# Two-layer token step: attention, gated linear recurrence, feed-forward blocks, final norm

A Trainium2 kernel in Tile, and a series of changes to it. Each change is traced through the code, then its result is given.

Weights arrive in column blocks by DMA into `raw` and are split by `unit` into a rounded high part and a low part, so that each product is three TensorE matmuls accumulated in one PSUM bank. ScalarE or a GpSimd DMA makes the high part, VectorE the low part. The "lru" phase runs a software pipeline over the eight column blocks, with scans on VectorE; `lru_end` finishes block 7 in pieces while `project_halves` in "ffn1" starts the output projection on blocks 0 to 6. Tile derives the semaphores from the accesses to each tile, and `issue_after` adds order inside one engine. Tags such as `raw`, `whi`, `wlo`, `whx` and `wlx` have three slots each, and a slot comes free once every access to its tile is done.

## The inputs

The reference program's inputs, by name, type and shape:

~~~text
x_prompt: float32 [1, 128, 1024]
x_sample: float32 [1, 512, 1024]
c: float32 [1, 1024]
cache_k: float32 [1, 1, 256, 16, 64]
cache_v: float32 [1, 1, 256, 16, 64]
state_h: float32 [1, 1, 2, 1024]
c_ctx: float32 [1024]
norm_g: float32 [2, 2, 1024]
w_mod: float32 [2, 1024, 6144]
b_mod: float32 [2, 6144]
attn_w_qkv: float32 [1, 1024, 3072]
attn_w_o: float32 [1, 1024, 1024]
attn_rpb: float32 [1, 16, 15, 31]
lru_w_in: float32 [1, 1024, 2048]
lru_conv_w: float32 [1, 4, 1024]
lru_conv_b: float32 [1, 1024]
lru_w_a: float32 [1, 2, 8, 128, 128]
lru_b_a: float32 [1, 2, 1024]
lru_w_i: float32 [1, 2, 8, 128, 128]
lru_b_i: float32 [1, 2, 1024]
lru_lam: float32 [1, 2, 1024]
lru_w_out: float32 [1, 1024, 1024]
ffn_w_gu: float32 [2, 1024, 5632]
ffn_w_down: float32 [2, 2816, 1024]
final_g: float32 [1024]
~~~

## The kernel

This version passes the check below. Parts that the changes do not touch are left out, as marked.

~~~python
from contextlib import ExitStack, contextmanager, nullcontext
import numpy as np
import concourse.bass as bass
import concourse.tile as tile
from concourse import mybir
from concourse.masks import make_identity
F32 = mybir.dt.float32
F32R = mybir.dt.float32r
AF = mybir.ActivationFunctionType
ALU = mybir.AluOpType
AX = mybir.AxisListType
P = 128
D = 1024
KT = D // P
NLAT = 512
NTOK = 640
PITCH = 656
NT = NTOK // P
CH = ((0, 320), (320, 640))
CHL = ((0, 384), (384, 640))
CHB = ((320, 642), (0, 320))
ROWS = 8
NH = 16
HD = 64
FF = 2816
NF = FF // P
PAST = 256
EPS = 1e-6
NEG = -1e30
VW = 256
LW = 643
NLT = 10
C0 = 515
LATPR = (slice(0, 512), slice(C0, LW))
FG = (1, 1, 1)
MODS = ((0, 2), (0, 4), (0, 3), (0, 5), (1, 1), (1, 0), (1, 4), (1, 3), (1, 2), (1, 5))
NB = 2
KH = KT // 2
HT = NTOK // 2
HB = KH * HT
DEH = 6
PLAIN = 3
CHN = (3, 3, 4, 4, 4, 4)
COLS = ["ng00", "ng01", "ng10", "ng11", "cw0", "cw1", "cw2", "cw3", "cb",
        "ba0", "ba1", "bi0", "bi1", "lam0", "lam1", "h0", "h1", "bsh", "bsc", "fg"] + [f"bm{l}{j}" for l, j in MODS]
CI = {n: i for i, n in enumerate(COLS)}
def _lay(inp):
    g = {k: np.asarray(v) for k, v in inp.items()}
    def colmajor(v):
        return v.reshape(KT, P).T
# ... lines 51 to 58 left out
    def toeplitz(lo, hi, fill):
        e = np.full((NH, ROWS, 47, ROWS), fill, np.float32)
        for r in range(ROWS):
            e[:, r, lo + 23:hi + 24, :] = rpb[:, 7 - r:15 - r, lo + 15:hi + 16].transpose(0, 2, 1)
        return e
# ... lines 64 to 72 left out
    def tiles(w):
        return w.reshape(-1, P, w.shape[1] // P, P).transpose(2, 1, 0, 3)
# ... lines 75 to 97 left out
OUTS = {"y": (D, CHL[0][1]), "yt": (NTOK - CHL[0][1], D), "nk": (D, P), "nv": (P, D), "nh": (P, 2 * KT)}
def _outs(r):
    y = np.concatenate([r["y"].T, r["yt"]])
    ys = np.roll(y[:NLAT].reshape(64, ROWS, D), -8, axis=0).transpose(1, 0, 2)
    return (np.ascontiguousarray(y[NLAT:]).reshape(1, P, D), np.ascontiguousarray(ys).reshape(1, NLAT, D),
            np.ascontiguousarray(r["nk"].T).reshape(1, 1, P, NH, HD), r["nv"].reshape(1, 1, P, NH, HD),
            np.ascontiguousarray(r["nh"].reshape(P, 2, KT).transpose(1, 2, 0)).reshape(1, 1, 2, D))
def _pieces(t0, t1):
    return [(s, max(a, t0), min(b, t1)) for s, a, b in ((0, 0, NLAT), (1, NLAT, NTOK)) if max(a, t0) < min(b, t1)]
class _Step:
    def __init__(self, ctx, nc, tc, i, o):
        self.ctx, self.nc, self.tc, self.i, self.o = ctx, nc, tc, i, o
        self.main = ctx.enter_context(tc.tile_pool(name="main", bufs=1))
        self.psum = ctx.enter_context(tc.tile_pool(name="psg", bufs=3, space=bass.MemoryType.PSUM))
        self.n, self.ng, self.nu = 0, 0, 0
        self.anchor, self.pbufs, self.lastq, self.tail = None, {}, {}, []
    def nm(self, s):
        self.n += 1
        return f"{s}_{self.n}"
    def t(self, shape, dt, tag, bufs=1, pool=None):
        return (pool or self.main).tile(shape, dt, tag=tag, name=self.nm(tag), bufs=bufs)
    def ps(self, tag=None):
        tag = tag if tag in self.ptags else self.ptags[0]
        return self.pp.tile([P, 512], F32, tag=tag, name=self.nm(tag), bufs=self.pbufs[tag])
    def pg(self, mx=True):
        self.ng += 1
        if mx and self.share and "mx" in self.pbufs and self.ng % 5 in (1, 3):
            return self.ps("mx")
        return self.psum.tile([P, 512], F32, tag="mm", name=self.nm("mm"), bufs=3)
    @contextmanager
    def phase(self, name, **tags):
        with self.tc.tile_pool(name="ps" + name, bufs=1, space=bass.MemoryType.PSUM, reuse_waits="tile") as self.pp, \
                self.tc.tile_pool(name=name, bufs=1, reuse_waits="tile") as self.sb:
            self.wx, self.quota = [tags.pop(t, 0) for t in ("wx", "quota")]
            self.ptags, self.pbufs, self.share = list(tags), tags, True
            yield self.sb
    def big(self, dt=F32R, n=NTOK):
        return self.t([P, KT, PITCH], dt, "big", 4)[:, :, 0:n]
    def unit(self, src, slot=None, after=None, nx=3, cast=False):
        nc = self.nc
        _, a, b = src.shape
        raw = self.t([P, a, b], F32, "raw", 3)
        nc.sync.dma_start(raw, src)
        if slot is None:
            self.nu += 1
            slot = "x" if self.wx and self.nu % 2 == 0 else "m"
        if slot == "x":
            hi = self.t([P, a, b], F32R, "whx", nx, self.sb)
            lo = self.t([P, a, b], F32R, "wlx", nx, self.sb)
        else:
            hi = self.t([P, a, b], F32R, "whi", 3)
            lo = self.t([P, a, b], F32R, "wlo", 3)
        if cast or self.ptags == ["at"]:
            nc.gpsimd.dma_start(hi, src)
        else:
            nc.scalar.copy(hi, raw)
        with self.pin(after):
            self.low = nc.vector.tensor_tensor(lo, raw, hi.bitcast(F32), ALU.subtract).ins
        return hi, lo
    def two(self, src, x):
        nc = self.nc
        n = src.shape[2]
        raw = self.t([P, 2, n, P], F32, "raw", 3)
        nc.sync.dma_start(raw, src.rearrange("f p k m -> p f k m"))
        hi = self.t([P, 2, n, P], F32R, "whx" if x else "whi", 3, self.sb if x else None)
        lo = self.t([P, 2, n, P], F32R, "wlx" if x else "wlo", 3, self.sb if x else None)
        self.split(hi, lo, raw)
        return [(hi[:, j], lo[:, j]) for j in range(2)]
    def ws(self, w, xhi, xlo, evac, fill=1, ch=CH):
        u = self.unit(w)
        self.fill(fill)
        for t0, t1 in ch:
            ps = self.chunk(u, xhi, xlo, t0, t1)
            if t1 > NTOK:
                self.bias = self.t([P, 2], F32, "bias", 8)
                self.nc.scalar.copy(self.bias, ps[:, NTOK - t0:])
                t1 = NTOK
            evac(t0, slice(t0, t1), ps[:, 0:t1 - t0])
    def keep(self, ps, n):
        after = self.done
        for _ in range(n):
            with self.tc.issue_after(after):
                after = self.nc.tensor.matmul(ps[:, 0:P], self.ones, self.ident, start=True, stop=True).ins
    def pin(self, ins):
        return self.tc.issue_after(ins) if ins is not None else nullcontext()
    def chunk(self, u, xhi, xlo, t0, t1, mx=True, pins={}):
        ps = self.pg(mx)[:, :t1 - t0]
        self.some(u, xhi, xlo, t0, t1, ps, range(u[0].shape[1]), pins)
        return ps
    def some(self, u, xhi, xlo, t0, t1, ps, ks, pins={}):
        nc = self.nc
        hi, lo = u
        last = hi.shape[1] - 1
        s = slice(t0, t1)
        for k in ks:
            with self.pin(pins.get(k)):
                nc.tensor.matmul(ps, hi[:, k], xhi[:, k, s], start=(k == 0), stop=False)
            nc.tensor.matmul(ps, hi[:, k], xlo[:, k, s], start=False, stop=False)
            self.done = nc.tensor.matmul(ps, lo[:, k], xhi[:, k, s], start=False, stop=(k == last)).ins
    def ast(self, w, xhi, xlo, evac):
        nc = self.nc
        us = []
        for k in range(2):
            u = self.unit(w[k])
            us += [(u[0][:, j], u[1][:, j]) for j in range(4)]
        for tk in range(NT):
# ... lines 204 to 222 left out
    def mod_ss(self, l, j0, nsub):
        A = self.t([P, 2, KT], F32, f"A{l}{nsub}", 1)
# ... lines 225 to 227 left out
        B = self.t([P, 2, KT], F32, f"B{l}{nsub}", 1)
        yield from self.mod_cols(l, j0, B)
        self.AB[l, nsub, 1] = B
    def mod_gate(self, l, j):
        G = self.t([P, 2, KT], F32, f"G{l}{j}", 1)
        yield from self.mod_cols(l, j, G)
        self.gcols[l, j] = G
# ... lines 235 to 242 left out
    def fill(self, n):
        for _ in range(min(n, self.quota)):
            self.quota -= 1
            next(self.mods, None)
    def need(self, d, key):
        while key not in d:
            next(self.mods)
        return d[key]
    def fin_A(self, A, l, nsub):
        g = self.col(f"ng{l}{nsub}")
        for s in range(2):
            self.nc.vector.scalar_tensor_tensor(A[:, s], A[:, s], 1.0, g, ALU.add, ALU.mult)
    def col(self, n, f=None):
        c = CI[n] * KT
        return self.cols[:, c:c + KT] if f is None else self.cols[:, c + f:c + f + 1]
    def start(self, hi, lo, sp, big):
# ... lines 259 to 268 left out
        last = {}
        def order(engine, step, after=None):
            with ExitStack() as st:
                for ins in (last.get(engine), after):
# ... lines 273 to 276 left out
        def pe(*args, **kw):
            return order("PE", lambda: nc.tensor.matmul(*args, **kw))
        def dve(op, *args, **kw):
            return order("DVE", lambda: op(*args, **kw))
        def act(*args, **kw):
            return order("ACT", lambda: nc.scalar.activation(*args, **kw))
# ... lines 283 to 285 left out
        def request(k0):
            for j in range(2):
                for h in range(2):
                    w = self.t([P, 4, n], F32, f"sw{k0}{j}{h}", 1, sp)
                    nc.sync.dma_start(w, self.i["wm0"][j, k0 // NB, h])
                    pieces[k0, j, h] = w
        def weights(f):
            raw, whi_, wlo_ = [self.t([P, KT, P], dt, v, 3) for dt, v in ((F32, "raw"), (F32R, "whi"), (F32R, "wlo"))]
            nc.sync.dma_start(raw, self.i["wqk"][f])
            us.append((whi_, wlo_, raw))
# ... lines 296 to 301 left out
        def keep(count=1):
            for _ in range(count):
                pe(aux[:, 0:256], self.ident, csp.rearrange("p k c -> p (k c)"), start=True, stop=True)
# ... lines 305 to 314 left out
        def vectors(k0, pm, j, h):
            w = pieces[k0, j, h]
            for k4 in range(4):
                pe(pm[32 * k4:32 * k4 + 32, j * n:j * n + n], csp[:, 4 * h + k4], w[:, k4], start=(h == 0), stop=(h == 1))
        def rows(k0, pm):
            row = self.t([P, 2 * n], F32, "row", 2, sp)
            act(row, pm, AF.Copy)
            return row
        def coefficients(k0, pm, row):
            for q in range(2 * NB):
                pe(aux[:, 264 + 2 * q:266 + 2 * q], row[:, q * P:q * P + P], sel, start=True, stop=True)
            B, A = [self.t([P, NB, 2], F32, v, 2, sp) for v in ("b0", "a0")]
            def per(v):
                return v[:, k0:k0 + NB].unsqueeze(2).broadcast_to([P, NB, 2])
# ... lines 329 to 353 left out
        def spread():
            for j, b in enumerate(blocks):
                pe(rr[j // 4][:, b % NLAT:b % NLAT + P], self.ones, dg[:, j], start=True, stop=True)
        def whi(j):
            hi_, lo_, raw = us[j]
            act(hi_, raw, AF.Copy)
        def wlo(j):
            hi_, lo_, raw = us[j]
            dve(nc.vector.tensor_tensor, lo_, raw, hi_.bitcast(F32), ALU.subtract)
        def normed(k):
            for s, a, b in _pieces(0, NTOK):
                v = self.x[:, k, a:b]
                dve(nc.vector.tensor_tensor, v, v, r[:, a:b] if k > 1 else rr[s][:, 0:b - a], ALU.mult)
        def high(k, A, B):
            for s, a, b in _pieces(0, NTOK):
                act(hi[:, k, a:b], self.x[:, k, a:b], AF.Identity, scale=A[:, s:s + 1], bias=B[:, s:s + 1])
        def scaled(k, A, B):
            for s, a, b in _pieces(0, NTOK):
                v = self.x[:, k, a:b]
                dve(nc.vector.tensor_scalar, v, v, A[:, s:s + 1], B[:, s:s + 1], ALU.mult, ALU.add)
        def low(k):
            dve(nc.vector.tensor_tensor, lo[:, k, 0:NTOK], self.x[:, k, 0:NTOK], hi[:, k, 0:NTOK].bitcast(F32), ALU.subtract)
        def products(k, kind, tiles=range(3), final="lh"):
            for j in tiles:
                w, m = us[j][kind == "lh"], (lo if kind == "hl" else hi)
                for c, (t0, t1) in enumerate(CH):
                    pe(pss[2 * j + c], w[:, k], m[:, k, t0:t1], start=(kind == "hh" and k == 0), stop=(kind == final and k == KT - 1))
# ... lines 381 to 402 left out
        def both(k0, kind, tiles=range(3), final="lh"):
            for k in range(k0, k0 + NB):
                products(k, kind, tiles, final)
# ... lines 406 to 466 left out
    def stat(self, t0, t1, kept=0):
        self.spread(self.moment(t0, t1, kept))
# ... lines 469 to 494 left out
    def modulate(self, k, a, b, A, B, v, hi, lo):
        nc = self.nc
        nc.vector.scalar_tensor_tensor(v, self.x[:, k, a:b], A, self.r[0][:, a - self.r[1]:b - self.r[1]], ALU.mult, ALU.mult)
        nc.scalar.activation(hi[:, k, a:b], v, AF.Identity, bias=B)
        nc.vector.scalar_tensor_tensor(lo[:, k, a:b], v, B, hi[:, k, a:b].bitcast(F32), ALU.add, ALU.subtract)
    def scale(self, k, t0, t1, key, hi, lo):
        A = self.need(self.AB, key + (0,))
        for s, a, b in _pieces(t0, t1):
            c = A[:, s, k:k + 1]
            self.nc.scalar.activation(hi[:, k, a:b], self.x[:, k, a:b], AF.Copy, scale=c)
            self.nc.vector.scalar_tensor_tensor(lo[:, k, a:b], self.x[:, k, a:b], c, hi[:, k, a:b].bitcast(F32), ALU.mult, ALU.subtract)
    def shift(self, key, hi, lo):
        B = self.need(self.AB, key + (1,)).rearrange("p s k -> p k s")
        self.split(hi[:, :, NTOK:NTOK + 2], lo[:, :, NTOK:NTOK + 2], B)
    def stats(self):
        rt = self.t([P, NTOK], F32, "r", 2)
        for t0, t1 in CH[::-1]:
            self.stat(t0, t1)
            self.nc.scalar.copy(rt[:, t0:t1], self.r[0][:, 0:t1 - t0])
        self.rt = rt
    def residual(self, f, t0, t1, ps, G, sq):
        for s, a, b in _pieces(t0, t1):
            xs = self.x[:, f, a:b]
            self.nc.vector.scalar_tensor_tensor(xs, ps[:, a - t0:b - t0], G[:, s, f:f + 1], xs, ALU.mult, ALU.add)
        if sq:
            self.square(f, t0, t1)
    def project(self, w, hi, lo, gk, nxt=None, done=None, ahead=False):
        G = self.need(self.gcols, gk)
# ... lines 523 to 533 left out
    def project_closing(self, w, hi, lo, gk, key, nh, nl, xd):
        G = self.need(self.gcols, gk)
        A, B = [self.need(self.AB, key + (j,)) for j in range(2)]
        us = []
        def out(f, t0, t1):
            self.residual(f, t0, t1, self.chunk(us[f], hi, lo, t0, t1), G, True)
            self.nc.sync.dma_start(xd[f * P:f * P + P, t0:t1], self.x[:, f, t0:t1])
        def normed(k, t0, t1):
            v = self.t([P, 384], F32, "nv", 3, self.sb)
            with self.pin(self.sq if t0 == 0 and k > 5 else None):
                for s, a, b in _pieces(t0, t1):
                    self.modulate(k, a, b, A[:, s, k:k + 1], B[:, s, k:k + 1], v[:, a - t0:b - t0], nh, nl)
# ... lines 546 to 561 left out
    def project_part(self, w, hi, lo, gk, also=None):
        G = self.need(self.gcols, gk)
# ... lines 564 to 569 left out
    def project_last(self, w, hi, lo, gk):
        nc = self.nc
        G = self.need(self.gcols, gk)
# ... lines 573 to 575 left out
        last = []
        def dve(op, *args, **kw):
            with self.pin(last[-1] if last else None):
                last.append(op(*args, **kw).ins)
            return last[-1]
# ... lines 581 to 606 left out
        def closed(k):
            v = self.x[:, k, 0:t0]
            dve(nc.vector.scalar_tensor_tensor, v, v, self.col("fg", k), rr, ALU.mult, ALU.mult)
            if k % 2:
                nc.sync.dma_start(dst[:, k - 1:k + 1], self.x[:, k - 1:k + 1, 0:t0])
# ... lines 612 to 641 left out
        def turn(f):
            for b in range(2):
                a = t0 + b * P
                nc.tensor.transpose(turned[2 * b + f // 4][:, f % 4 * P:f % 4 * P + P], self.x[:, f, a:a + P], self.ident)
# ... lines 646 to 661 left out
    def queries(self):
        nc = self.nc
        Q = self.t([P, NTOK], F32, "r", 2)
        Qr = Q[:, 0:NLAT].rearrange("p (b c r) -> p b c r", b=4, r=ROWS)[:, :, ::-1]
        def cr(v):
            return v.rearrange("p (c r) -> p c r", r=ROWS)
# ... lines 668 to 677 left out
    def keys_tile(self):
        nc = self.nc
        K = self.t([P, 960], F32, "K", 1)
# ... lines 681 to 688 left out
    def qk(self, p, hi, lo, ap, Q=None, K=None, O=None):
# ... lines 690 to 698 left out
        QS = self.t([P, 2, NTOK], F32R, "QS", 2, ap)
        KS = self.t([P, 2, 960], F32R, "KS", 2, ap)
        KZ = self.kz[p % 2]
# ... lines 702 to 719 left out
    def vq(self, q, hi, lo, V):
        nc = self.nc
        def ev(tk, ps):
            nc.scalar.copy(V[:, tk, q * VW:q * VW + VW], ps)
        self.ast(self.i["wv"][q], hi, lo, ev)
    def keys(self, k, b):
        w = k[:, b * P:b * P + 256]
        return bass.AP(tensor=w.tensor, offset=w.offset, ap=[list(w.ap[0]), [576 - b * P, 2], [1, 256]])
# ... lines 728 to 785 left out
    def attend(self, p, QS, KS, KZ, V, O, ap, between=None):
# ... lines 787 to 790 left out
        for a in range(2):
# ... lines 792 to 795 left out
            for sl, e in ((0, "etoe"), (1, "emid"), (2, "etoe")):
                E = self.i[e]
# ... lines 798 to 840 left out
    def ffn(self, l, hi, lo, fp, last):
        nc = self.nc
        f0 = 0
        for ci, n in enumerate((8, 7, 7)):
# ... lines 845 to 872 left out
            else:
                self.project(w, hhi, hlo, (l, 5), done=lambda f: self.fill(FG[2]))
            f0 += n
    def blocks(self, t, names):
        v = t.rearrange("p k t -> p (k t)")
        v = v[:, v.shape[1] - len(names) * HB:]
        for j, n in enumerate(names):
            self.X[n] = v[:, j * HB:j * HB + HB].rearrange("p (k t) -> p k t", k=KH)
    def normed(self, k, t0, t1, key):
        nc = self.nc
        A, B = [self.need(self.AB, key + (j,)) for j in range(2)]
        for s, a, b in _pieces(t0, t1):
            v = self.x[:, k, a:b]
            nc.vector.scalar_tensor_tensor(v, v, A[:, s, k:k + 1], self.rt[:, a:b], ALU.mult, ALU.mult)
            nc.scalar.activation(v, v, AF.Identity, bias=B[:, s, k:k + 1])
    def halve(self, n, k, v):
        return self.split(self.X[n + "h"][:, k], self.X[n + "l"][:, k], v)
    def first_half(self, k, key):
        self.normed(k, 0, HT, key)
        self.halve("B11" if k < KH else "B21", k % KH, self.x[:, k, 0:HT])
    def second_half(self, k, key):
        b12, b22 = [self.x[:, j, HT:NTOK] for j in (k, k + KH)]
        for j, n, v in ((k, "B12", b12), (k + KH, "B22", b22)):
            self.normed(j, HT, NTOK, key)
            self.halved = self.halve(n, k, v)
    def sums(self, k, xd):
        nc = self.nc
        b11, b12, b21, b22 = [self.x[:, j, a:a + HT] for j in (k, k + KH) for a in (0, HT)]
        t2 = self.t([P, HT], F32, "c22", 2, self.sb)
        with self.pin(self.halved):
            nc.vector.tensor_tensor(b11, b12, b11, ALU.subtract)
        nc.vector.tensor_tensor(t2, b22, b11, ALU.subtract)
        nc.vector.tensor_tensor(b12, b22, b12, ALU.subtract)
        t4 = nc.gpsimd.tensor_tensor(b21, b21, t2, ALU.subtract).ins
        self.pw = t4 if k < 2 else self.pw
        for n, v in (("T1", b11), ("T2", t2), ("T3", b12)):
            self.halve(n, k, v)
        nc.sync.dma_start(self.x[:, k], xd[k * P:k * P + P])
    def last_sum(self, k, xd):
        self.halve("T4", k, self.x[:, k + KH, 0:HT])
        self.nc.sync.dma_start(self.x[:, k + KH], xd[(k + KH) * P:(k + KH) * P + P])
    def project_halves(self, w, hi, lo, gk, key, xd, ended):
        def out(f, t0, t1, ps):
            self.residual(f, t0, t1, ps, G, True)
            self.nc.sync.dma_start(xd[f * P:f * P + P, t0:t1], self.x[:, f, t0:t1])
        G = self.need(self.gcols, gk)
        us = [self.unit(w[f], "m") for f in range(3)]
        early = [(f, t0, t1) for f in range(3) for c, (t0, t1) in enumerate(CH) if c == 0 or f < KT - DEH]
        pss = [(self.ps("mx") if j % 2 else self.pg(False))[:, 0:HT] for j in range(len(early))]
        for (f, t0, t1), ps in zip(early, pss):
            self.some(us[f], hi, lo, t0, t1, ps, range(KT - 3))
        def turn(k, turns, pin=None):
            for (f, t0, t1), ps in turns:
                for part in us[f]:
                    with self.pin(pin):
                        pin = self.done = self.nc.tensor.matmul(ps, part[:, k], hi[:, k, t0:t1], start=False, stop=False).ins
            for (f, t0, t1), ps in turns:
                self.done = self.nc.tensor.matmul(ps, us[f][0][:, k], lo[:, k, t0:t1], start=False, stop=(k == KT - 1)).ins
                if k == KT - 1:
                    with self.pin(self.low):
                        out(f, t0, t1, ps)
        sides = [[e for e in zip(early, pss) if e[0][1:] == c] for c in CH]
        for k in range(KT - 3, KT - 1):
            turn(k, sides[0] + sides[1])
        us.append(self.unit(w[3], "x", ended, cast=True))
        self.keep(self.ps("at"), 4)
        turn(KT - 1, sides[0])
        t0, t1 = CH[0]
        ps = self.ps("mx")[:, 0:HT]
        for j, (part, v) in enumerate(((0, hi), (0, lo), (1, hi))):
            if j == 2:
                turn(KT - 1, sides[1], self.done)
            for k in range(KT):
                self.done = self.nc.tensor.matmul(ps, us[3][part][:, k], v[:, k, t0:t1], start=(j == k == 0),
                                                  stop=(j == 2 and k == KT - 1)).ins
        out(3, t0, t1, ps)
        for f in range(4, KT):
            us.append(self.unit(w[f], "mx"[f % 2]))
            out(f, *CH[0], self.chunk(us[f], hi, lo, *CH[0], pins={0: self.done} if f == 4 else {}))
        self.rt = self.t([P, NTOK], F32, "r", 2)
        for c, (t0, t1) in enumerate(CH):
            for f in range(KT - DEH, KT) if c else ():
                out(f, t0, t1, self.chunk(us[f], hi, lo, t0, t1))
                j = f - KT + DEH
                for k in range(max(0, 2 * j - 2), 2 * j) if f < KT - 1 else ():
                    self.first_half(k, key)
            self.stat(t0, t1)
            self.nc.scalar.copy(self.rt[:, t0:t1], self.r[0][:, 0:t1 - t0])
    def gate_weights(self, l, f):
        nc = self.nc
        raw = self.t([P, KT, P], F32, "raw", 3)
        nc.sync.dma_start(raw, self.i["gu"][l, f])
        hi = self.t([P, KT, P], F32R, "whi", 3)
        lo = self.t([P, KT, P], F32R, "wlo", 3)
        self.split(hi, lo, raw)
        W = {n: (hi[:, a:a + KH], lo[:, a:a + KH]) for n, a in (("A11", 0), ("A12", KH))}
        return {"W": W, "g": raw, "u": self.i["gu"][l, NF + f]}
    def sum_weights(self, q):
        nc, W, g = self.nc, q["W"], q["g"]
        q["u"], src = self.t([P, KT, P], F32, "raw", 3), q["u"]
        nc.sync.dma_start(q["u"], src)
        ss = [self.t([P, KT, P], F32, "sum", 2, self.sb) for _ in range(2)]
        s1, s2, s3, s4 = [s[:, a:a + KH] for s in ss for a in (0, KH)]
        g1, g2, u1, u2 = [t[:, a:a + KH] for t in (g, q["u"]) for a in (0, KH)]
        for o, x, y, op in ((s1, u1, u2, ALU.add), (s2, s1, g1, ALU.subtract), (s3, g1, u1, ALU.subtract), (s4, g2, s2, ALU.subtract)):
            with self.tc.issue_after(self.pw):
                nc.gpsimd.tensor_tensor(o, x, y, op)
        for s, names in zip(ss, (("S1", "S2"), ("S3", "S4"))):
            hi, lo = [self.t([P, KT, P], F32R, n, 3, self.sb) for n in ("whx", "wlx")]
            self.split(hi, lo, s)
            for n, a in zip(names, (0, KH)):
                W[n] = hi[:, a:a + KH], lo[:, a:a + KH]
    def last_weights(self, q):
        hi, lo = [self.t([P, KH, P], F32R, n, 1, self.sb) for n in ("wuh", "wul")]
        self.split(hi, lo, q["u"][:, KH:])
        q["W"]["A22"] = hi, lo
    def held(self, n, k):
        if not self.hold or not n or k not in (0, 5):
            return nullcontext()
        return self.tc.issue_after(self.at if n == 1 and k == 0 else self.rr)
    def product(self, ps, W, X, start):
        nc = self.nc
# ... lines 995 to 1000 left out
    def snap(self, ps):
        s = self.t([P, HT], F32, "snap", 3, self.sb)
        self.nc.scalar.copy(s, ps)
        return s
    def total(self, ps, s, tag):
        o = self.t([P, HT], F32, tag, 2 if tag == "c22" else 3, self.sb)
        self.nc.vector.tensor_tensor(o, ps, s, ALU.add)
        if tag != "c22":
            self.nc.scalar.activation(o, o, AF.Silu)
        return o
    def hidden(self, j, c, u, g):
        nc = self.nc
        hi, lo = [t[:, j, c * HT:c * HT + HT] for t in (self.hhi, self.hlo)]
        nc.vector.tensor_tensor(g, u, g, ALU.mult)
        self.split(hi, lo, g)
    def pair_a(self, q):
        W = q["W"]
# ... lines 1018 to 1033 left out
    def pair_c(self, q):
        W, b = q["W"], q["b"]
        self.product(b, W["A22"], "T4", False)
        self.hidden(q["j"], 0, b, q["g1"])
        self.product(q["c"], W["S4"], "B22", False)
        self.hidden(q["j"], 1, q["c22"], self.total(q["c"], q["u2"], "g"))
    def plain(self, us, c, xd=None):
        nc, n = self.nc, 0
        for j, pair in enumerate(us):
# ... lines 1043 to 1056 left out
            if c:
                self.sums(j, xd)
    def ffn_halves(self, l, key, xd):
        us = [[self.unit(self.i["gu"][l, c * NF + f], None, self.sq if f else None) for c in range(2)] for f in range(PLAIN)]
        self.hold = True
# ... lines 1062 to 1068 left out
        for k in range(KH - 1):
            self.last_sum(k, xd)
        def rest():
            self.sums(KH - 1, xd)
            self.last_sum(KH - 1, xd)
# ... lines 1074 to 1100 left out
    def lru_prep(self, pool):
# ... lines 1102 to 1106 left out
        def sm(tag):
            return self.t([P, n], F32, tag, 1)
# ... lines 1109 to 1136 left out
        nc.vector.tensor_scalar(self.hb, self.cols[:, c:c + 4 * KT], 0.5, None, ALU.mult)
    def halves(self, w, hi, lo, ev, after=None, slot=None):
        u = self.unit(w, slot, after, 2)
        return [lambda t0=t0, t1=t1, **kw: ev(t0, self.chunk(u, hi, lo, t0, t1, **kw)) for t0, t1 in CHL]
    def lru_xr(self, f, hi, lo, after=None):
        xr = self.xrs[f % 2]
        nat = xr[:, 2:514].rearrange("p (r c) -> p c r", r=ROWS)
        def ev(t0, ps):
            for o, a, b, r in ((nat[:, 56:64], 0, 64, ROWS), (nat[:, 0:40], 64, 384, ROWS),
                               (nat[:, 40:56], 384, 512, ROWS), (xr[:, 517:645], 512, 640, 0)):
                if t0 <= a and b <= t0 + 384:
                    v = ps[:, a - t0:b - t0]
                    self.nc.scalar.copy(o, v.rearrange("p (c r) -> p c r", r=r) if r else v)
        return self.halves(self.i["wi"][KT + f], hi, lo, ev, after)
    def turn(self, table, step):
        if table != self.table:
            self.table = table
            with self.pin(self.last_act):
                self.last_act = self.nc.scalar.preload_act_table(table).ins
        with self.pin(self.last_act):
            self.last_act = step().ins
    def lru_a(self, f, lp):
        nc, xr = self.nc, self.xrs[f % 2]
        gw = self.t([P, 2, 2, P], F32, "gw", 2, lp)
        nc.sync.dma_start(gw, self.i["wg"][f])
        xc = self.t([P, LW], F32, "xc", 2, lp)
        nc.scalar.activation(xc, xr[:, 0:LW], AF.Identity, scale=self.col("cw0", f), bias=self.col("cb", f))
        for j in range(1, 4):
            nc.vector.scalar_tensor_tensor(xc, xr[:, j:j + LW], self.col(f"cw{j}", f), xc, ALU.mult, ALU.add)
        def lt():
            return self.t([P, 2, LW], F32, "lt", NLT, lp)
        tr, ti = lt(), lt()
        for w, tl in enumerate((tr, ti)):
            for d in range(2):
                c = (w * 2 + d) * KT + f
                ps = self.pp.tile([P, 1024], F32, tag="gp", name=self.nm("gp"), bufs=2)
                for s0, s1 in ((0, 512), (512, LW)):
                    nc.tensor.matmul(ps[:, s0:s1], gw[:, w, d], xc[:, s0:s1], start=True, stop=True)
                self.turn(AF.Exp, lambda: nc.scalar.activation(tl[:, d], ps[:, 0:LW], AF.Tanh, scale=0.5, bias=self.hb[:, c:c + 1]))
        nc.vector.scalar_tensor_tensor(ti, ti, 1.0, xc[:, None, :].broadcast_to([P, 2, LW]), ALU.add, ALU.mult)
        return lt, tr, ti
    def lru_b(self, f, lt, tr, ti):
        nc = self.nc
        a = lt()
        nc.vector.tensor_scalar(tr, tr, -1.0, None, ALU.max)
        for d in range(2):
            n4 = self.sm4[:, d * KT + f:d * KT + f + 1]
            self.turn(AF.Exp, lambda: nc.scalar.activation(a[:, d], tr[:, d], AF.Exp, scale=n4, bias=n4))
        nc.vector.scalar_tensor_tensor(ti, a, 1.0, ti, ALU.add, ALU.mult)
        for d in range(2):
            p2 = self.sp2[:, d * KT + f:d * KT + f + 1]
            self.turn(AF.Exp, lambda: nc.scalar.activation(tr[:, d], tr[:, d], AF.Tanh, scale=p2, bias=p2))
        self.turn(AF.Sqrt, lambda: nc.scalar.activation(tr, tr, AF.Sqrt, scale=0.25))
        if f == KT - 1:
            return a, ti, tr
        nc.vector.tensor_tensor(ti, ti, tr, ALU.mult)
        return a, ti
    def scan(self, f, a, h, d, part):
        init = 0.0 if part else self.col(f"h{d}", f)
        hv, av = [t[:, d, LATPR[part]] if d == 0 else t[:, d, LATPR[part]][:, ::-1] for t in (h, a)]
        return self.nc.vector.tensor_tensor_scan(hv, av, hv, init, ALU.mult, ALU.add)
    def directions(self, y, h, c0, c1, q0):
        fn, bn = [h[:, d, 0:NLAT].rearrange("p (r c) -> p c r", r=ROWS) for d in range(2)]
        yv = y[:, q0:q0 + (c1 - c0) * ROWS].rearrange("p (c r) -> p c r", r=ROWS)
        return self.nc.vector.tensor_tensor(yv, fn[:, c0:c1], bn[:, c0:c1], ALU.add)
    def states(self, f, h):
        ends = bass.AP(tensor=h.tensor, offset=h[:, 0, LW - 1:LW].offset, ap=[list(h.ap[0]), [C0 + 1, 2]])
        return self.nc.vector.tensor_copy(self.st.rearrange("p (d k) -> p k d", d=2)[:, f], ends)
    def lru_c(self, f, a, h):
        for d in range(2):
            for part in range(2):
                self.scan(f, a, h, d, part)
        self.states(f, h)
        y = a[:, 0, 0:NTOK]
        for piece in ((56, 64, 0), (0, 56, 64)):
            self.directions(y, h, *piece)
        self.nc.vector.tensor_tensor(y[:, NLAT:NTOK], h[:, 0, C0:LW], h[:, 1, C0:LW], ALU.add)
        return y
    def lru_d(self, f, y, G, yhi, ylo):
        self.nc.vector.tensor_tensor(y, y, G, ALU.mult)
        self.split(yhi[:, f, 0:NTOK], ylo[:, f, 0:NTOK], y)
    def lru_end(self, f, a, h, root, G, yhi, ylo):
        nc = self.nc
        y = a[:, 0, 0:NTOK]
        ins = None
        def dve(step, *args):
            nonlocal ins
            with self.pin(ins):
                ins = step(*args).ins
        def rooted(part):
            v = h[:, :, LATPR[part]]
            dve(nc.vector.tensor_tensor, v, v, root[:, :, LATPR[part]], ALU.mult)
        def gated(t0, t1):
            dve(nc.vector.tensor_tensor, y[:, t0:t1], y[:, t0:t1], G[:, t0:t1], ALU.mult)
            nc.scalar.copy(yhi[:, f, t0:t1], y[:, t0:t1])
        def low(t0, t1):
            dve(nc.vector.tensor_tensor, ylo[:, f, t0:t1], y[:, t0:t1], yhi[:, f, t0:t1].bitcast(F32), ALU.subtract)
        rooted(0)
        for d in range(2):
            dve(self.scan, f, a, h, d, 0)
        for piece in ((56, 64, 0), (0, 32, 64)):
            dve(self.directions, y, h, *piece)
        gated(*CH[0])
        rooted(1)
        dve(self.scan, f, a, h, 0, 1)
        low(*CH[0])
        dve(self.scan, f, a, h, 1, 1)
        dve(self.directions, y, h, 32, 56, 320)
        dve(nc.vector.tensor_tensor, y[:, NLAT:NTOK], h[:, 0, C0:LW], h[:, 1, C0:LW], ALU.add)
        gated(*CH[1])
        low(*CH[1])
        with self.pin(ins):
            self.states(f, h)
        return ins
    def split(self, hi, lo, v, after=(None, None)):
        with self.pin(after[1]):
            self.nc.scalar.copy(hi, v)
        with self.pin(after[0]):
            return self.nc.vector.tensor_tensor(lo, v, hi.bitcast(F32), ALU.subtract).ins
    def lru_gate(self, f, hi, lo, lp, after=None):
        nc = self.nc
        G = self.t([P, NTOK], F32, "gl", 3, lp)
        def ev(t0, ps):
            if t0 == 0 or f == KT - 1:
                nc.scalar.copy(G[:, t0:t0 + ps.shape[1]], ps)
            if t0 == 0:
                return
            for v, o in ((G, G),) if f == KT - 1 else ((ps, G[:, t0:NTOK]), (G[:, 0:t0], G[:, 0:t0])):
                self.turn(AF.Gelu_apprx_tanh, lambda: nc.scalar.activation(o, v, AF.Gelu_apprx_tanh))
        return G, self.halves(self.i["wi"][f], hi, lo, ev, after)
    def new_x(self, st):
        pool = st.enter_context(self.tc.tile_pool(name="x", bufs=1, reuse_waits="tile"))
        self.x = self.t([P, KT, NTOK], F32, "x", 1, pool)
    def load_x(self, src):
        for k in range(0, KT, 2):
            self.nc.sync.dma_start(self.x[:, k:k + 2], src[k * P:k * P + 2 * P].rearrange("(k p) t -> p k t", p=P))
    def run(self):
        nc, tc, i, o = self.nc, self.tc, self.i, self.o
# ... lines 1275 to 1282 left out
        nc.vector.memset(self.ones, 1.0)
        self.st = self.t([P, 2 * KT], F32, "st", 1)
        self.cs = self.t([P, 2 * KT], F32, "cs", 1)
        dram = self.ctx.enter_context(tc.tile_pool(name="dram", bufs=1, space=bass.MemoryType.DRAM))
        mpool, xpool = ExitStack(), ExitStack()
        self.csb = self.t([P, 2, D], F32, "csb", 1, mpool.enter_context(tc.tile_pool(name="mods", bufs=1)))
        self.mask = self.t([P, 64], F32, "mask", 1)
        nc.scalar.dma_start(self.mask, i["mask"])
        self.AB, self.gcols = {}, {}
        wbig = self.big(F32, PITCH)
        xhi = self.big()
        xlo = self.big()
        with self.phase("start", at=1, ss=1, kk=3) as sp:
            ccr = self.t([2 * KT, P], F32, "ccr", 1, sp)
            nc.sync.dma_start(ccr, i["cc"])
            pc = self.pg()
            nc.tensor.transpose(pc[:, :2 * KT], ccr, self.ident[:2 * KT, :2 * KT])
            nc.scalar.activation(self.cs, pc[:, :2 * KT], AF.Silu)
            self.x = self.big(F32)
            Q, K, Q1 = self.start(xhi, xlo, sp, wbig)
        self.mods = self.modulations()
        V = self.big(F32, PITCH)
        V = V.rearrange("p k t -> p (k t)")[:, 0:NT * D].rearrange("p (t d) -> p t d", t=NT)
        O = self.big(F32)
        with self.phase("attn", tp=2, sp=2, op=1, quota=24) as ap:
            self.kz = [self.t([P, 2, 960], F32R, f"KZ{j}", 1, ap) for j in range(2)]
            def padded(j):
                for a in range(2):
                    nc.vector.memset(self.kz[j][HD - a * HD:P - a * HD, a].bitcast(F32), 0.0)
            padded(0)
            QK = self.qk(0, xhi, xlo, ap, Q, K)
            with self.pin(self.parted[0]):
                padded(1)
            self.vq(0, xhi, xlo, V)
            for p in range(8):
                if p == 3:
                    with self.pin(self.anchor):
                        self.lru_prep(ap)
                new = []
                self.attend(p, *QK, V, O, ap, (lambda: new.extend(self.qk(7, xhi, xlo, ap, None, None, O))) if p == 6 else None)
                if p == 5:
                    self.need(self.AB, (0, 1, 1))
                if p < 7:
                    QK = new or self.qk(p + 1, xhi, xlo, ap, None if p else Q1)
                    if p % 2 == 1:
                        self.vq((p + 1) // 2, xhi, xlo, V)
                if p == 6:
                    ohi, olo = self.outs
                    for k in range(1, KT - 1):
                        self.split(ohi[:, k], olo[:, k], O[:, k], self.parted)
            self.anchor = None
            self.split(ohi[:, KT - 1], olo[:, KT - 1], O[:, KT - 1])
            nc.sync.dma_start(o["nv"], V[:, 4])
        xhi = self.big(n=PITCH)
        xlo = self.big(n=PITCH)
        self.new_x(xpool)
        self.load_x(i["x"])
        xd = dram.tile([D, NTOK], F32, tag="xd", name="xd")
        with self.phase("ffn0", at=2, rr=1, mx=2, wx=2, quota=56) as fp:
            self.project(i["wo"], ohi, olo, (0, 2), ((0, 1), xhi, xlo), None, True)
            def last(w, hhi, hlo, gk):
                self.nh, self.nl = self.big(n=PITCH), self.big(n=PITCH)
                self.project_closing(w, hhi, hlo, gk, (1, 0), self.nh, self.nl, xd)
            self.ffn(0, xhi, xlo, fp, last)
        xpool.close()
        mpool.close()
        xhi, xlo = self.nh, self.nl
        yhi = self.big()
        ylo = self.big()
        with self.phase("lru", at=1) as lp:
            A, B, C, G = {}, {}, {}, {}
            self.table, self.last_act = AF.Gelu_apprx_tanh, None
            self.xrs = [self.t([P, 648], F32, f"xr{j}", 1, lp) for j in range(2)]
            for xr in self.xrs:
                for a, b in ((0, 2), (514, 517), (645, 648)):
                    nc.gpsimd.memset(xr[:, a:b], 0.0)
            def gate(g, after=None):
                G[g], halves = self.lru_gate(g, xhi, xlo, lp, after)
                return halves
            x0, g0, x1 = self.lru_xr(0, xhi, xlo), gate(0, self.sq), self.lru_xr(1, xhi, xlo, self.dg)
            x0[0](pins={3: self.at})
            g0[0](pins={0: self.rr})
            for step in (x1[0], x0[1], g0[1]):
                step()
            for t in range(KT + 2):
                if t < KT:
                    A[t] = self.lru_a(t, lp)
                if t + 1 < KT:
                    for step in self.lru_xr(t + 1, xhi, xlo) if t else x1[1:]:
                        step()
                if 0 < t <= KT:
                    B[t - 1] = self.lru_b(t - 1, *A.pop(t - 1))
                if t > KT:
                    ended = self.lru_end(t - 2, *B.pop(t - 2), G.pop(t - 2), yhi, ylo)
                elif t > 1:
                    C[t - 2] = self.lru_c(t - 2, *B.pop(t - 2))
                for g in {KT - 1: (KT - 3, KT - 2), KT: (KT - 1,)}.get(t, (t - 2,)):
                    for step in gate(g) if 0 < g < KT - 1 + (t == KT) else ():
                        step()
                if 1 < t <= KT:
                    self.lru_d(t - 2, C.pop(t - 2), G.pop(t - 2), yhi, ylo)
        x1, x2 = self.big(n=PITCH), self.big(n=PITCH)
        self.new_x(self.ctx)
        self.load_x(xd)
        with self.phase("ffn1", at=1, mx=3, mc=1, wx=2) as fp:
            self.X = {}
            self.blocks(x1, ("B11h", "B11l", "B21h", "B21l"))
            self.blocks(x2, ("B22h", "B22l", "T1h", "T1l"))
            self.blocks(self.t([P, 2 * KH, HT], F32R, "xt", 1, fp), ("T4h", "T4l"))
            self.X["B12h"], self.X["B12l"] = self.X["T4h"], self.X["T4l"]
            self.project_halves(i["wlo"], yhi, ylo, (1, 2), (1, 1), xd, ended)
            nc.gpsimd.dma_start(o["nh"], self.st)
            self.hhi, self.hlo = self.big(n=PITCH), self.big(n=PITCH)
            for t, n in ((self.hhi, "T2"), (self.hlo, "T3")):
                self.blocks(t, (n + "h", n + "l"))
            self.hhi, self.hlo = [t[:, :, 0:NTOK] for t in (self.hhi, self.hlo)]
            self.ffn_halves(1, (1, 1), xd)
def build(nc, tc, i, o):
    with ExitStack() as ctx:
        _Step(ctx, nc, tc, i, o).run()
def kernel(**inputs):
# ... lines 1404 to 1407 left out
    ins = {k: nc.dram_tensor(f"in_{k}", v.shape, F32, kind="ExternalInput").ap() for k, v in arrays.items()}
    outs = {k: nc.dram_tensor(f"out_{k}", s, F32, kind="ExternalOutput").ap() for k, s in OUTS.items()}
# ... lines 1410 to 1414 left out
~~~

## The check

Each version is built for the chip and then run in the instruction-level simulator with its race detector on. The run must end, and the outputs must be finite and agree with the reference within bounds. A version can fail by a data race (a PSUM bank conflict among them), a semaphore race, a deadlock, NaN or inf, wrong values, a read of memory that it has not written, or a refusal by the build. The simulator fills memory that was never written with NaN and refuses most reads of bytes that still belong to an earlier tile. Tile gives a tile its slot at its first write; tiles of one tag take their slots in the order in which the code first writes them, while other ready work may be reordered; a deadlock over slots is found when the kernel is built.

## Change 1, to the kernel above

~~~diff
--- before.py
+++ after.py
@@ -151,8 +151,8 @@
             nc.gpsimd.dma_start(hi, src)
         else:
             nc.scalar.copy(hi, raw)
-        with self.pin(after):
-            self.low = nc.vector.tensor_tensor(lo, raw, hi.bitcast(F32), ALU.subtract).ins
+        with self.tc.issue_after(after) if after else nullcontext():
+            nc.vector.tensor_tensor(lo, raw, hi.bitcast(F32), ALU.subtract)
         return hi, lo
     def two(self, src, x):
         nc = self.nc
@@ -929,8 +929,7 @@
             for (f, t0, t1), ps in turns:
                 self.done = self.nc.tensor.matmul(ps, us[f][0][:, k], lo[:, k, t0:t1], start=False, stop=(k == KT - 1)).ins
                 if k == KT - 1:
-                    with self.pin(self.low):
-                        out(f, t0, t1, ps)
+                    out(f, t0, t1, ps)
         sides = [[e for e in zip(early, pss) if e[0][1:] == c] for c in CH]
         for k in range(KT - 3, KT - 1):
             turn(k, sides[0] + sides[1])
@@ -948,7 +947,7 @@
         out(3, t0, t1, ps)
         for f in range(4, KT):
             us.append(self.unit(w[f], "mx"[f % 2]))
-            out(f, *CH[0], self.chunk(us[f], hi, lo, *CH[0], pins={0: self.done} if f == 4 else {}))
+            out(f, *CH[0], self.chunk(us[f], hi, lo, *CH[0]))
         self.rt = self.t([P, NTOK], F32, "r", 2)
         for c, (t0, t1) in enumerate(CH):
             for f in range(KT - DEH, KT) if c else ():
@@ -1245,8 +1244,7 @@
         dve(nc.vector.tensor_tensor, y[:, NLAT:NTOK], h[:, 0, C0:LW], h[:, 1, C0:LW], ALU.add)
         gated(*CH[1])
         low(*CH[1])
-        with self.pin(ins):
-            self.states(f, h)
+        dve(self.states, f, h)
         return ins
     def split(self, hi, lo, v, after=(None, None)):
         with self.pin(after[1]):
@@ -1381,6 +1379,7 @@
                         step()
                 if 1 < t <= KT:
                     self.lru_d(t - 2, C.pop(t - 2), G.pop(t - 2), yhi, ylo)
+            nc.gpsimd.dma_start(o["nh"], self.st)
         x1, x2 = self.big(n=PITCH), self.big(n=PITCH)
         self.new_x(self.ctx)
         self.load_x(xd)
@@ -1391,7 +1390,6 @@
             self.blocks(self.t([P, 2 * KH, HT], F32R, "xt", 1, fp), ("T4h", "T4l"))
             self.X["B12h"], self.X["B12l"] = self.X["T4h"], self.X["T4l"]
             self.project_halves(i["wlo"], yhi, ylo, (1, 2), (1, 1), xd, ended)
-            nc.gpsimd.dma_start(o["nh"], self.st)
             self.hhi, self.hlo = self.big(n=PITCH), self.big(n=PITCH)
             for t, n in ((self.hhi, "T2"), (self.hlo, "T3")):
                 self.blocks(t, (n + "h", n + "l"))
~~~

The change drops the recorded `self.low`, the ordering built on it and the pin of unit 4 on `self.done`, puts `states` into the `dve` chain, and moves the `nh` store into the "lru" phase. Two things are to be checked: whether the instructions of `project_halves` still find an order in which every tile slot is freed, and whether `self.st` is complete when the DMA to `o["nh"]` reads it.

`us[0]`, `us[1]` and `us[2]` fill the three slots of `whi` and `wlo`; units 3, 5 and 7 fill those of `whx` and `wlx`. `us[4]` needs the slot of `us[0]`, and `us[6]` that of `us[1]`. Their last readers stand in `turn(KT - 1, sides[1], self.done)`, ahead of `for f in range(4, KT):`, and the second-half loop reads units 2 to 7 only. Each `raw` is read only inside its own `unit`.

Every removed pin pointed back to an earlier instruction, as does the remaining pin on `ended`. The order of the code therefore satisfies all waits, and each tag is served in that order. A PSUM tile of 512 fp32 is a whole 2 KiB bank, so an earlier `start=True` of unit 4 clears no other group's bits.

`states` writes columns `f` and `KT + f` of `self.st`. `lru_c` calls it for blocks 0 to 6 and `lru_end` for block 7, which makes all 16 columns. The DMA to `o["nh"]` follows the loop in the code, so Tile makes it wait for all eight writes.

Verdict: it passes the check.

Result: the version passed the check.

## Change 2, on top of change 1

~~~diff
--- before.py
+++ after.py
@@ -911,7 +911,7 @@
     def last_sum(self, k, xd):
         self.halve("T4", k, self.x[:, k + KH, 0:HT])
         self.nc.sync.dma_start(self.x[:, k + KH], xd[(k + KH) * P:(k + KH) * P + P])
-    def project_halves(self, w, hi, lo, gk, key, xd, ended):
+    def project_halves(self, w, hi, lo, gk, key, xd, rest):
         def out(f, t0, t1, ps):
             self.residual(f, t0, t1, ps, G, True)
             self.nc.sync.dma_start(xd[f * P:f * P + P, t0:t1], self.x[:, f, t0:t1])
@@ -933,7 +933,7 @@
         sides = [[e for e in zip(early, pss) if e[0][1:] == c] for c in CH]
         for k in range(KT - 3, KT - 1):
             turn(k, sides[0] + sides[1])
-        us.append(self.unit(w[3], "x", ended, cast=True))
+        us.append(self.unit(w[3], "x", rest))
         self.keep(self.ps("at"), 4)
         turn(KT - 1, sides[0])
         t0, t1 = CH[0]
~~~

The change renames the parameter `ended` of `project_halves` to `rest` and makes the high part of `w[3]` with a ScalarE copy from `raw` instead of a GpSimd DMA. Two things are to be checked: whether the ScalarE copy into `whx` can take its place without a circular wait, and whether `hi` and `lo` of that unit still sum to the weight.

In "ffn1" `self.ptags` is `["at", "mx", "mc"]`, so without `cast` the unit takes `nc.scalar.copy(hi, raw)`. That copy needs a loaded `raw` and the first of three `whx` slots. The `raw` is the fourth of `project_halves`; its slot comes from `us[0]`, whose two readers, the high copy and the low subtract, stand earlier in the code.

The value passed as `rest` is still `ended`, the `states` instruction of block 7, and only the low subtract is pinned behind it. Every access to a "lru" tile is earlier in the code than this copy, and none of them reads `whx`. Should the copy have to wait for bytes of that phase, the wait points backwards only. Units 5 and 7 take the other two `whx` slots, so no circle arises.

`hi` now holds `raw` as ScalarE rounds it to `F32R`. `lo` is formed from `raw` and `hi.bitcast(F32)`, the bits really stored, so it carries what that rounding left. The two parts sum to the weight within the rounding of `lo`, as they do for `us[0]` to `us[2]`.

Verdict: it passes the check.

Result: the version passed the check.

## Change 3, on top of change 2

~~~diff
--- before.py
+++ after.py
@@ -133,7 +133,7 @@
             yield self.sb
     def big(self, dt=F32R, n=NTOK):
         return self.t([P, KT, PITCH], dt, "big", 4)[:, :, 0:n]
-    def unit(self, src, slot=None, after=None, nx=3, cast=False):
+    def unit(self, src, slot=None, after=None, nx=3):
         nc = self.nc
         _, a, b = src.shape
         raw = self.t([P, a, b], F32, "raw", 3)
@@ -147,11 +147,11 @@
         else:
             hi = self.t([P, a, b], F32R, "whi", 3)
             lo = self.t([P, a, b], F32R, "wlo", 3)
-        if cast or self.ptags == ["at"]:
+        if self.ptags == ["at"]:
             nc.gpsimd.dma_start(hi, src)
         else:
-            nc.scalar.copy(hi, raw)
-        with self.tc.issue_after(after) if after else nullcontext():
+            self.cast = nc.scalar.copy(hi, raw).ins
+        with self.pin(after() if callable(after) else after):
             nc.vector.tensor_tensor(lo, raw, hi.bitcast(F32), ALU.subtract)
         return hi, lo
     def two(self, src, x):
@@ -1198,9 +1198,6 @@
         fn, bn = [h[:, d, 0:NLAT].rearrange("p (r c) -> p c r", r=ROWS) for d in range(2)]
         yv = y[:, q0:q0 + (c1 - c0) * ROWS].rearrange("p (c r) -> p c r", r=ROWS)
         return self.nc.vector.tensor_tensor(yv, fn[:, c0:c1], bn[:, c0:c1], ALU.add)
-    def states(self, f, h):
-        ends = bass.AP(tensor=h.tensor, offset=h[:, 0, LW - 1:LW].offset, ap=[list(h.ap[0]), [C0 + 1, 2]])
-        return self.nc.vector.tensor_copy(self.st.rearrange("p (d k) -> p k d", d=2)[:, f], ends)
     def lru_c(self, f, a, h):
         for d in range(2):
             for part in range(2):
@@ -1211,41 +1208,49 @@
             self.directions(y, h, *piece)
         self.nc.vector.tensor_tensor(y[:, NLAT:NTOK], h[:, 0, C0:LW], h[:, 1, C0:LW], ALU.add)
         return y
-    def lru_d(self, f, y, G, yhi, ylo):
-        self.nc.vector.tensor_tensor(y, y, G, ALU.mult)
-        self.split(yhi[:, f, 0:NTOK], ylo[:, f, 0:NTOK], y)
     def lru_end(self, f, a, h, root, G, yhi, ylo):
         nc = self.nc
-        y = a[:, 0, 0:NTOK]
         ins = None
         def dve(step, *args):
             nonlocal ins
             with self.pin(ins):
                 ins = step(*args).ins
+        def gated(a, b, cast=None):
+            dve(nc.vector.tensor_tensor, y[:, a:b], y[:, a:b], G[:, a:b], ALU.mult)
+            with self.pin(cast):
+                nc.scalar.copy(yhi[:, f, a:b], y[:, a:b])
+        def low(a, b):
+            dve(nc.vector.tensor_tensor, ylo[:, f, a:b], y[:, a:b], yhi[:, f, a:b].bitcast(F32), ALU.subtract)
+        def total(c0, c1, q0):
+            dve(self.directions, y, h, c0, c1, q0)
         def rooted(part):
             v = h[:, :, LATPR[part]]
             dve(nc.vector.tensor_tensor, v, v, root[:, :, LATPR[part]], ALU.mult)
-        def gated(t0, t1):
-            dve(nc.vector.tensor_tensor, y[:, t0:t1], y[:, t0:t1], G[:, t0:t1], ALU.mult)
-            nc.scalar.copy(yhi[:, f, t0:t1], y[:, t0:t1])
-        def low(t0, t1):
-            dve(nc.vector.tensor_tensor, ylo[:, f, t0:t1], y[:, t0:t1], yhi[:, f, t0:t1].bitcast(F32), ALU.subtract)
+        y = a[:, 0, 0:NTOK]
         rooted(0)
         for d in range(2):
             dve(self.scan, f, a, h, d, 0)
-        for piece in ((56, 64, 0), (0, 32, 64)):
-            dve(self.directions, y, h, *piece)
+        total(56, 64, 0)
+        total(0, 32, 64)
         gated(*CH[0])
-        rooted(1)
-        dve(self.scan, f, a, h, 0, 1)
-        low(*CH[0])
-        dve(self.scan, f, a, h, 1, 1)
-        dve(self.directions, y, h, 32, 56, 320)
-        dve(nc.vector.tensor_tensor, y[:, NLAT:NTOK], h[:, 0, C0:LW], h[:, 1, C0:LW], ALU.add)
-        gated(*CH[1])
-        low(*CH[1])
-        dve(self.states, f, h)
-        return ins
+        def rest():
+            rooted(1)
+            dve(self.scan, f, a, h, 0, 1)
+            low(*CH[0])
+            dve(self.scan, f, a, h, 1, 1)
+            total(32, 56, 320)
+            dve(nc.vector.tensor_tensor, y[:, NLAT:NTOK], h[:, 0, C0:LW], h[:, 1, C0:LW], ALU.add)
+            gated(*CH[1], self.cast)
+            low(*CH[1])
+            dve(self.states, f, h)
+            return ins
+        return rest
+    def states(self, f, h):
+        ends = bass.AP(tensor=h.tensor, offset=h[:, 0, LW - 1:LW].offset, ap=[list(h.ap[0]), [C0 + 1, 2]])
+        return self.nc.vector.tensor_copy(self.st.rearrange("p (d k) -> p k d", d=2)[:, f], ends)
+    def lru_d(self, f, y, G, yhi, ylo):
+        self.nc.vector.tensor_tensor(y, y, G, ALU.mult)
+        self.split(yhi[:, f, 0:NTOK], ylo[:, f, 0:NTOK], y)
     def split(self, hi, lo, v, after=(None, None)):
         with self.pin(after[1]):
             self.nc.scalar.copy(hi, v)
@@ -1371,7 +1376,7 @@
                 if 0 < t <= KT:
                     B[t - 1] = self.lru_b(t - 1, *A.pop(t - 1))
                 if t > KT:
-                    ended = self.lru_end(t - 2, *B.pop(t - 2), G.pop(t - 2), yhi, ylo)
+                    rest = self.lru_end(t - 2, *B.pop(t - 2), G.pop(t - 2), yhi, ylo)
                 elif t > 1:
                     C[t - 2] = self.lru_c(t - 2, *B.pop(t - 2))
                 for g in {KT - 1: (KT - 3, KT - 2), KT: (KT - 1,)}.get(t, (t - 2,)):
@@ -1379,7 +1384,6 @@
                         step()
                 if 1 < t <= KT:
                     self.lru_d(t - 2, C.pop(t - 2), G.pop(t - 2), yhi, ylo)
-            nc.gpsimd.dma_start(o["nh"], self.st)
         x1, x2 = self.big(n=PITCH), self.big(n=PITCH)
         self.new_x(self.ctx)
         self.load_x(xd)
@@ -1389,7 +1393,8 @@
             self.blocks(x2, ("B22h", "B22l", "T1h", "T1l"))
             self.blocks(self.t([P, 2 * KH, HT], F32R, "xt", 1, fp), ("T4h", "T4l"))
             self.X["B12h"], self.X["B12l"] = self.X["T4h"], self.X["T4l"]
-            self.project_halves(i["wlo"], yhi, ylo, (1, 2), (1, 1), xd, ended)
+            self.project_halves(i["wlo"], yhi, ylo, (1, 2), (1, 1), xd, rest)
+            nc.gpsimd.dma_start(o["nh"], self.st)
             self.hhi, self.hlo = self.big(n=PITCH), self.big(n=PITCH)
             for t, n in ((self.hhi, "T2"), (self.hlo, "T3")):
                 self.blocks(t, (n + "h", n + "l"))
~~~

The change defers the second half of `lru_end` to a closure `rest` called by `unit`, records `self.cast`, and issues the second `yhi` copy after it. Two things are to be checked: whether the ScalarE order from `self.cast` to the `yhi` copy closes no cycle of waits, and whether `a`, `h`, `root` and `G` still own their bytes when `rest` runs.

`unit` for `w[3]` traces `self.cast = nc.scalar.copy(hi, raw).ins` and then calls `rest`, so `gated(*CH[1], self.cast)` puts the second `yhi` copy behind the copy into this unit's `whx`. `low(*CH[1])` and `states` follow that `yhi` copy. The pools "x" and "ffn1" open after "lru" has closed and stand in its bytes. `x` takes 20,480 bytes per partition and `xt` 10,240, together more than the 22,104 of the "lru" tiles other than `lt`, so `whx` lies over the ten slots of the `lt` tiles, which take 5,144 bytes each.

`a`, `h`, `root` and `G` do own their bytes through `rest`, because a release waits for every accessor. The `whx` copy thus waits for `lt` tiles that `rest` reads, while `rest` waits for the copy.

The slots then run out. `us[0]` and `us[1]` keep `whi` until `turn(KT - 1, sides[1], self.done)` reads `yhi` 320:640, and `us[2]` until the second half, so `w[4]` gets no `whi`. The `whx` of `w[5]` cannot be written before that of `w[3]`. `w[3]`, `w[4]` and `w[5]` hold all three `raw`, the `raw` of `w[6]` waits, and the build deadlocks.

Verdict: it deadlocks.

Result: the version deadlocked.

~~~text
DeadlockException: Deadlock detected!
Tile raw_1797_11179 (needed by I-11180, InstDMACopy from kernel.py::140) is waiting for a slot of tag 'raw' of pool 'main' (bufs=3); all of that tag's slots are held by raw_1777_11017, raw_1787_11107, raw_1792_11143.
Tile whi_1788_11109 (needed by I-11111, InstTensorCopy from kernel.py::153) is waiting for a slot of tag 'whi' of pool 'main' (bufs=3); all of that tag's slots are held by whi_1764_10891, whi_1767_10897, whi_1770_10903.
If the tiles on a line above must be live at the same time, raise bufs= for their tag or give some of them another tag.
  line 1413, in kernel: with tile.TileContext(nc, schedule_with_timeline_sim=True) as tc:
~~~
